# Expert loop: odd passes pick their token rows from SBUF with a one-hot matmul, and even passes keep the indirect gather

A Trainium2 kernel in raw Bass, reviewed for correctness before it was run.

## The reference

~~~python
import math
import jax, jax.numpy as jnp
from jax import lax
import numpy as np
D_MODEL = 1024
BATCH = 1
SEQ = 512
DEPTH = 2
HEAD_DIM = 64
N_TOK_HEADS = 12
TOK_W = N_TOK_HEADS * HEAD_DIM
N_MEM_HEADS = 4
MEM_W = N_MEM_HEADS * HEAD_DIM
MIX_W = TOK_W + MEM_W
N_MEM = 256
Q_BLOCK = 128
DECAY_LORA = 64
AAA_LORA = 64
GATE_LORA = 128
RWKV_SHIFT_W = 3 * TOK_W + DECAY_LORA + AAA_LORA + GATE_LORA
RWKV_IN_W = RWKV_SHIFT_W + MEM_W
FOX_IN_W = 4 * TOK_W + N_TOK_HEADS + MEM_W
N_EXPERTS = 64
TOP_K = 6
D_EXPERT = 256
D_SHARED = 256
ROUTED_SCALE = 2.5
EXPERT_BLOCK = 128
N_FOX_LAYERS = (DEPTH + 1) // 2
N_RWKV_LAYERS = DEPTH // 2
DEEPNORM_ALPHA = (2 * DEPTH) ** 0.25
DEEPNORM_BETA = (8 * DEPTH) ** -0.25
LN_EPS = 1e-5
GN_EPS = 64e-5
kernel_name = 'hybrid_fox_rwkv7_memxattn_moe_deepnorm'
def layer_norm(x, g, b):
    xf = x.astype(jnp.float32)
    mu = jnp.mean(xf, axis=-1, keepdims=True)
    var = jnp.mean(jnp.square(xf - mu), axis=-1, keepdims=True)
    return ((xf - mu) * lax.rsqrt(var + LN_EPS) * g + b).astype(x.dtype)
def token_shift(h):
    return jnp.pad(h[:, :-1], ((0, 0), (1, 0), (0, 0)))
def split_heads(t, n_heads):
    return t.reshape(t.shape[0], t.shape[1], n_heads, HEAD_DIM)
def memory_cross_attention(q_mem, k_mem, v_mem):
    B_, S_, _ = q_mem.shape
    q = split_heads(q_mem, N_MEM_HEADS)
    s = jnp.einsum('bshd,bmhd->bhsm', q, k_mem).astype(jnp.float32) * (HEAD_DIM ** -0.5)
    p = jax.nn.softmax(s, axis=-1).astype(v_mem.dtype)
    return jnp.einsum('bhsm,bmhd->bshd', p, v_mem).reshape(B_, S_, MEM_W)
def forgetting_attention(q, k, v, c):
    cT = jnp.swapaxes(c, 1, 2)
    scale = HEAD_DIM ** -0.5
    n_blocks = q.shape[1] // Q_BLOCK
    outs = []
    for blk in range(n_blocks):
        q0 = blk * Q_BLOCK
        q1 = q0 + Q_BLOCK
        s = jnp.einsum('bqhd,bkhd->bhqk', q[:, q0:q1], k[:, :q1]).astype(jnp.float32) * scale
        s = s + cT[:, :, q0:q1, None] - cT[:, :, None, :q1]
        causal = jnp.arange(q1)[None, :] <= jnp.arange(q0, q1)[:, None]
        s = jnp.where(causal, s, -jnp.inf)
        p = jax.nn.softmax(s, axis=-1).astype(v.dtype)
        outs.append(jnp.einsum('bhqk,bkhd->bqhd', p, v[:, :q1]))
    return jnp.concatenate(outs, axis=1)
def fox_mix(x, w_in, b_f):
    h = x @ w_in
    q, k, v, og, fl, q_mem = jnp.split(
        h, [TOK_W, 2 * TOK_W, 3 * TOK_W, 4 * TOK_W, 4 * TOK_W + N_TOK_HEADS], axis=-1)
    log_f = jax.nn.log_sigmoid((fl + b_f).astype(jnp.float32))
    c = jnp.cumsum(log_f, axis=1)
    o = forgetting_attention(split_heads(q, N_TOK_HEADS), split_heads(k, N_TOK_HEADS),
                             split_heads(v, N_TOK_HEADS), c)
    tok = o.reshape(x.shape[0], x.shape[1], TOK_W) * jax.nn.sigmoid(og)
    return tok.astype(x.dtype), q_mem
def wkv7_scan(r, w, k, v, a, b):
    B_, S_, H_, N_ = r.shape
    def step(state, inp):
        r_t, w_t, k_t, v_t, a_t, b_t = inp
        sa = jnp.einsum('bhij,bhj->bhi', state, a_t)
        state = (state * w_t[:, :, None, :] + sa[..., None] * b_t[:, :, None, :]
                 + v_t[..., None] * k_t[:, :, None, :])
        return state, jnp.einsum('bhij,bhj->bhi', state, r_t)
    xs = tuple(jnp.moveaxis(t, 1, 0) for t in (r, w, k, v, a, b))
    state0 = jnp.zeros((B_, H_, N_, N_), jnp.float32)
    _, y = lax.scan(step, state0, xs)
    return jnp.moveaxis(y, 0, 1)
def rwkv7_mix(x, w_in, mu, w0, w2, a0, a2, g2, k_k, k_a, r_k, lnx_g, lnx_b):
    B_, S_, _ = x.shape
    h = x @ w_in
    hs = h[..., :RWKV_SHIFT_W].astype(jnp.float32)
    hs = hs + mu * (token_shift(hs) - hs)
    r, k, v, wd, ad, gd = jnp.split(
        hs, [TOK_W, 2 * TOK_W, 3 * TOK_W, 3 * TOK_W + DECAY_LORA, 3 * TOK_W + DECAY_LORA + AAA_LORA], axis=-1)
    q_mem = h[..., RWKV_SHIFT_W:]
    w = -jax.nn.softplus(-(w0 + jnp.tanh(wd) @ w2)) - 0.5
    decay = jnp.exp(-jnp.exp(w))
    a = jax.nn.sigmoid(a0 + ad @ a2)
    g = jax.nn.sigmoid(gd) @ g2
    kk = split_heads(k * k_k, N_TOK_HEADS)
    kk = kk / jnp.maximum(jnp.sqrt(jnp.sum(kk * kk, axis=-1, keepdims=True)), 1e-12)
    k = k * (1.0 + (a - 1.0) * k_a)
    rh = split_heads(r, N_TOK_HEADS)
    kh = split_heads(k, N_TOK_HEADS)
    vh = split_heads(v, N_TOK_HEADS)
    ah = split_heads(a, N_TOK_HEADS)
    y = wkv7_scan(rh, split_heads(decay, N_TOK_HEADS), kh, vh, -kk, kk * ah)
    m = jnp.mean(y, axis=-1, keepdims=True)
    var = jnp.mean(jnp.square(y - m), axis=-1, keepdims=True)
    y = ((y - m) * lax.rsqrt(var + GN_EPS)).reshape(B_, S_, TOK_W) * lnx_g + lnx_b
    y = split_heads(y, N_TOK_HEADS) + jnp.sum(rh * kh * r_k, axis=-1, keepdims=True) * vh
    tok = y.reshape(B_, S_, TOK_W) * g
    return tok.astype(x.dtype), q_mem
def moe_ffn(x2, w_router, router_bias, w_gate, w_up, w_down, w_sh_gate, w_sh_up, w_sh_down):
    T = x2.shape[0]
    TK = T * TOP_K
    scores = jax.nn.sigmoid((x2 @ w_router).astype(jnp.float32))
    _, idx = lax.top_k(scores + router_bias.astype(jnp.float32), TOP_K)
    gate = jnp.take_along_axis(scores, idx, axis=1)
    gate = gate / jnp.sum(gate, axis=-1, keepdims=True) * ROUTED_SCALE
    e = idx.reshape(-1)
    tok = jnp.arange(TK, dtype=jnp.int32) // TOP_K
    gflat = gate.reshape(-1)
    counts = jnp.bincount(e, length=N_EXPERTS)
    padded = (counts + EXPERT_BLOCK - 1) // EXPERT_BLOCK * EXPERT_BLOCK
    ends = jnp.cumsum(padded)
    starts = ends - padded
    order = jnp.argsort(e)
    e_sorted = e[order]
    rank = jnp.arange(TK, dtype=jnp.int32) - (jnp.cumsum(counts) - counts)[e_sorted]
    dest = starts[e_sorted] + rank
    n_slots = TK + N_EXPERTS * EXPERT_BLOCK
    n_blocks = n_slots // EXPERT_BLOCK
    slot_tok = jnp.full((n_slots,), T, jnp.int32).at[dest].set(tok[order])
    slot_gate = jnp.zeros((n_slots,), jnp.float32).at[dest].set(gflat[order])
    block_exp = jnp.minimum(
        jnp.searchsorted(ends, jnp.arange(n_blocks, dtype=ends.dtype) * EXPERT_BLOCK, side='right'),
        N_EXPERTS - 1)
    x_pad = jnp.concatenate([x2, jnp.zeros((1, x2.shape[1]), x2.dtype)], axis=0)
    def body(acc, blk):
        tok_b, gate_b, eb = blk
        xb = x_pad[tok_b]
        hb = jax.nn.silu(xb @ w_gate[eb]) * (xb @ w_up[eb])
        yb = hb @ w_down[eb]
        return acc.at[tok_b].add((yb * gate_b[:, None]).astype(acc.dtype)), None
    acc, _ = lax.scan(body, jnp.zeros((T + 1, x2.shape[1]), x2.dtype),
                      (slot_tok.reshape(n_blocks, EXPERT_BLOCK),
                       slot_gate.reshape(n_blocks, EXPERT_BLOCK), block_exp))
    shared = (jax.nn.silu(x2 @ w_sh_gate) * (x2 @ w_sh_up)) @ w_sh_down
    return acc[:T] + shared
def setup_inputs(seed: int = 0) -> dict:
    key = jax.random.key(seed)
    ks = jax.random.split(key, 32)
    n = lambda k, shape: jax.random.normal(k, shape, jnp.float32)
    D = D_MODEL
    NF, NR = N_FOX_LAYERS, N_RWKV_LAYERS
    return {
        'x': n(ks[0], (BATCH, SEQ, D)),
        'mem': n(ks[1], (BATCH, N_MEM, D)),
        'mem_ln_g': 1.0 + 0.02 * n(ks[2], (D,)),
        'mem_ln_b': 0.02 * n(ks[3], (D,)),
        'w_mem_kv': n(ks[4], (D, 2 * MEM_W)) * D ** -0.5,
        'fox_w_in': n(ks[5], (NF, D, FOX_IN_W)) * D ** -0.5,
        'fox_b_f': 2.0 + 0.5 * n(ks[6], (NF, N_TOK_HEADS)),
        'rwkv_w_in': n(ks[7], (NR, D, RWKV_IN_W)) * D ** -0.5,
        'rwkv_mu': jax.random.uniform(ks[8], (NR, RWKV_SHIFT_W), jnp.float32),
        'rwkv_w0': -2.0 + 1.5 * n(ks[9], (NR, TOK_W)),
        'rwkv_w2': n(ks[10], (NR, DECAY_LORA, TOK_W)) * 0.5 * DECAY_LORA ** -0.5,
        'rwkv_a0': 0.5 * n(ks[11], (NR, TOK_W)),
        'rwkv_a2': n(ks[12], (NR, AAA_LORA, TOK_W)) * 0.5 * AAA_LORA ** -0.5,
        'rwkv_g2': n(ks[13], (NR, GATE_LORA, TOK_W)) * GATE_LORA ** -0.5,
        'rwkv_k_k': 1.0 + 0.1 * n(ks[14], (NR, TOK_W)),
        'rwkv_k_a': 1.0 + 0.1 * n(ks[15], (NR, TOK_W)),
        'rwkv_r_k': 0.1 * n(ks[16], (NR, N_TOK_HEADS, HEAD_DIM)),
        'rwkv_lnx_g': 1.0 + 0.02 * n(ks[17], (NR, TOK_W)),
        'rwkv_lnx_b': 0.02 * n(ks[18], (NR, TOK_W)),
        'w_out': n(ks[19], (DEPTH, MIX_W, D)) * MIX_W ** -0.5 * DEEPNORM_BETA,
        'ln1_g': 1.0 + 0.02 * n(ks[20], (DEPTH, D)),
        'ln1_b': 0.02 * n(ks[21], (DEPTH, D)),
        'w_router': n(ks[22], (DEPTH, D, N_EXPERTS)) * D ** -0.5,
        'router_bias': 0.01 * n(ks[23], (DEPTH, N_EXPERTS)),
        'w_exp_gate': n(ks[24], (DEPTH, N_EXPERTS, D, D_EXPERT)) * D ** -0.5,
        'w_exp_up': n(ks[25], (DEPTH, N_EXPERTS, D, D_EXPERT)) * D ** -0.5,
        'w_exp_down': n(ks[26], (DEPTH, N_EXPERTS, D_EXPERT, D)) * D_EXPERT ** -0.5 * DEEPNORM_BETA,
        'w_sh_gate': n(ks[27], (DEPTH, D, D_SHARED)) * D ** -0.5,
        'w_sh_up': n(ks[28], (DEPTH, D, D_SHARED)) * D ** -0.5,
        'w_sh_down': n(ks[29], (DEPTH, D_SHARED, D)) * D_SHARED ** -0.5 * DEEPNORM_BETA,
        'ln2_g': 1.0 + 0.02 * n(ks[30], (DEPTH, D)),
        'ln2_b': 0.02 * n(ks[31], (DEPTH, D)),
    }
def reference(x, mem, mem_ln_g, mem_ln_b, w_mem_kv, fox_w_in, fox_b_f, rwkv_w_in, rwkv_mu,
              rwkv_w0, rwkv_w2, rwkv_a0, rwkv_a2, rwkv_g2, rwkv_k_k, rwkv_k_a, rwkv_r_k,
              rwkv_lnx_g, rwkv_lnx_b, w_out, ln1_g, ln1_b, w_router, router_bias,
              w_exp_gate, w_exp_up, w_exp_down, w_sh_gate, w_sh_up, w_sh_down, ln2_g, ln2_b):
    B_, S_, D = x.shape
    kv = layer_norm(mem, mem_ln_g, mem_ln_b) @ w_mem_kv
    k_mem = split_heads(kv[..., :MEM_W], N_MEM_HEADS)
    v_mem = split_heads(kv[..., MEM_W:], N_MEM_HEADS)
    for i in range(DEPTH):
        j = i // 2
        if i % 2 == 0:
            tok, q_mem = fox_mix(x, fox_w_in[j], fox_b_f[j])
        else:
            tok, q_mem = rwkv7_mix(x, rwkv_w_in[j], rwkv_mu[j], rwkv_w0[j], rwkv_w2[j], rwkv_a0[j],
                                   rwkv_a2[j], rwkv_g2[j], rwkv_k_k[j], rwkv_k_a[j], rwkv_r_k[j],
                                   rwkv_lnx_g[j], rwkv_lnx_b[j])
        mem_out = memory_cross_attention(q_mem, k_mem, v_mem)
        mixed = jnp.concatenate([tok, mem_out.astype(tok.dtype)], axis=-1) @ w_out[i]
        x = layer_norm(DEEPNORM_ALPHA * x + mixed, ln1_g[i], ln1_b[i])
        ffn = moe_ffn(x.reshape(B_ * S_, D), w_router[i], router_bias[i], w_exp_gate[i], w_exp_up[i],
                      w_exp_down[i], w_sh_gate[i], w_sh_up[i], w_sh_down[i]).reshape(B_, S_, D)
        x = layer_norm(DEEPNORM_ALPHA * x + ffn, ln2_g[i], ln2_b[i])
    return x
_drawn_inputs = setup_inputs
def setup_inputs(seed=0):
    import zlib
    import numpy as np
    out = dict(_drawn_inputs(seed))
    spreads = {}
    factors = {'mem_ln_g': 5.24,
     'rwkv_w2': 3.202,
     'rwkv_k_k': 2.849,
     'rwkv_lnx_g': 4.712,
     'rwkv_lnx_b': 4.843}
    for name, (base, spread) in spreads.items():
        noise = np.random.default_rng([zlib.crc32(name.encode()), seed]).standard_normal(out[name].shape)
        drawn = base * np.exp(spread * noise) if base else spread * noise
        out[name] = __import__('jax').numpy.asarray(drawn.astype(out[name].dtype))
    for name, factor in factors.items():
        out[name] = (out[name] * factor).astype(out[name].dtype)
    return out
~~~

## The kernel before

This version passed the check below.

Parts that the change does not touch are left out, as marked.

~~~python
from contextlib import ExitStack
import numpy as np
import concourse.bass as bass
from concourse import mybir
F32, BF16, I32, U32 = mybir.dt.float32, mybir.dt.bfloat16, mybir.dt.int32, mybir.dt.uint32
ALU, ACT, AX = mybir.AluOpType, mybir.ActivationFunctionType, mybir.AxisListType
P = 128
D = 1024
T = 512
NT = T // P
KD = D // P
DEPTH = 2
HD = 64
NH = 12
NMH = 4
TOKW = NH * HD
MEMW = NMH * HD
NMEM = 256
E = 64
TOPK = 6
FE = 256
SLOTS = 64
PAIRS = E // 2
EXTRA = T // SLOTS - 1
MAX_PASSES = PAIRS + T * TOPK // SLOTS
NOBODY = 4096
PASS_STEPS = 2
BY_VECTOR = 3
BY_TENSOR = TOPK - BY_VECTOR
FIXED = 4
SORTED_PAIRS = PAIRS - FIXED // 2
ROUNDS = 5
ROUTED_SCALE = 2.5
ALPHA = (2 * DEPTH) ** 0.25
LN_EPS = 1e-5
BW = 32
BLOCKS = P // BW
GN_EPS = 64e-5
class Names:
    pass
class Chain:
    def __init__(self, eng, sem, start=0):
        self.eng, self.sem, self.n = eng, sem, start
    def inc(self, ins):
        ins.then_inc(self.sem, 1)
        self.n = self.n + 1
        return ins
    def __call__(self, ins):
        self.inc(ins)
        self.eng.wait_ge(self.sem, self.n)
class Phase(ExitStack):
# ... lines 52 to 54 left out
    def sem(self, name):
        self.sems.append(self.nc.alloc_semaphore(name=name))
# ... lines 57 to 65 left out
def constants(K, scope):
    nc = K.nc
    def sb(name, shape, dt=F32):
        return scope.enter_context(nc.sbuf_tensor(name, shape, dt))
# ... lines 70 to 92 left out
    K.gates = sb("gates", [P, NT, TOPK])
    K.plan_pair = sb("plan_pair", [1, MAX_PASSES + 4], I32)
    K.plan_level = sb("plan_level", [1, MAX_PASSES + 4], I32)
    K.plan_slot = sb("plan_slot", [1, MAX_PASSES + 4], I32)
    K.plan_end = sb("plan_end", [1, PAIRS], I32)
    K.plan_turns = sb("plan_turns", [1, 1], I32)
    K.plan_expert = sb("plan_expert", [1, E], I32)
    scratch = sb("iota_scratch", [P, T], I32)
    K.constants_made = scope.enter_context(nc.semaphore("constants_made"))
    def make(pool):
# ... lines 103 to 157 left out
class SharedDown:
    def __init__(self, K, L):
        self.room = scope = ExitStack()
        self.hidden = scope.enter_context(K.nc.sbuf_tensor(f"sh_h{L}", [P, 2, T], F32, side="right"))
        self.w = scope.enter_context(K.nc.sbuf_tensor(f"w_shd{L}", [P, 2, D], F32, side="right"))
        self.src = K.in_["w_sh_down"][L].rearrange("(j p) d -> p j d", p=P)
        self.loaded = scope.enter_context(K.nc.semaphore(f"w_shd{L}_loaded"))
    def load(self, eng):
        eng.dma_start(self.w[:], self.src).then_inc(self.loaded, 16)
def routed_experts_tables(K, L, shared):
    nc, X, XT, ident = K.nc, K.X, K.XT, K.ident
    B = K.banks
    with Phase(nc) as scope:
        def sb(name, shape, dt=F32):
            return scope.enter_context(nc.sbuf_tensor(f"{name}{L}", shape, dt))
# ... lines 173 to 182 left out
        top_f = sb("top_f", [P, NT, 8])
        hot = sb("hot", [P, NT * TOPK, E])
        hot_w = sb("hot_w", [P, NT * TOPK, E])
        mask = sb("mask", [P, NT, E])
# ... lines 187 to 220 left out
        with nc.Block() as block:
            @block.sync
            def _(sp):
# ... lines 224 to 227 left out
                shared.load(sp)
                sp.dma_start(K.x_rows.rearrange("(t p) d -> p t d", p=P), X[:]).then_inc(stored, 16)
                for i in range(2):
                    for m in range(3):
# ... lines 232 to 235 left out
            def _(pe):
                for k in range(KD):
                    if k >= 4:
                        pe.wait_ge(xt_a if k % 2 == 0 else xt_d, (k - 4) // 2 + 1)
                    for t in range(NT):
                        last = pe.transpose(B[k % 4][:, t * P:(t + 1) * P], K.Xk[:, t, k, :], ident[:])
                    last.then_inc(turned, 1)
                pe.wait_ge(loaded, 32)
# ... lines 244 to 296 left out
            def _(dve):
# ... lines 298 to 311 left out
                step(dve.tensor_copy(top_f[:], top_at[:]))
                hot4 = hot[:].rearrange("p (t j) e -> p t j e", t=NT)
                hotw4 = hot_w[:].rearrange("p (t j) e -> p t j e", t=NT)
                for t in range(NT):
# ... lines 316 to 360 left out
                step(dve.tensor_scalar_add(K.rank[:, :, 0:E], K.rank[:, :, 0:E], -1.0))
                cnt = B[5][:, NT * E:(NT + 1) * E].rearrange("p (i a) -> p i a", a=2)
                step(dve.tensor_reduce(most[:, :, 0], cnt, AX.X, ALU.max))
                step(dve.tensor_tensor(over[:], most[:].to_broadcast([P, PAIRS, EXTRA]), K.levels[:].unsqueeze(1).to_broadcast([P, PAIRS, EXTRA]), ALU.is_gt))
                step(dve.tensor_reduce(n_extra[:], over[:], AX.X, ALU.add))
                step(dve.tensor_scalar_add(n_extra[:], n_extra[:], 1.0))
                step(dve.tensor_tensor_scan(end[:], n_extra[:], n_extra[:], 0.0, ALU.add, ALU.bypass))
                step(dve.tensor_scalar(turn[:], K.iota_s[:, 0:MAX_PASSES].rearrange("p (k u) -> p k u", u=2)[:, :, 0],
                                       end[:, PAIRS - 1:PAIRS], None, ALU.is_lt))
                step(dve.tensor_reduce(gsum[:, 0, :], turn[:], AX.X, ALU.add))
                step.inc(dve.tensor_copy(K.plan_turns[:], gsum[0:1, 0, :]))
                step(dve.scalar_tensor_tensor(gsum[:, 1, :], gsum[:, 0, :], 2.0, end[:, PAIRS - 1:PAIRS], ALU.mult, ALU.subtract))
                step(dve.tensor_scalar(end[:, 1:PAIRS], end[:, 1:PAIRS], gsum[:, 1, :], None, ALU.add))
                step.inc(dve.tensor_copy(K.plan_end[:], end[0:1, :]))
                number = K.slot_cols[:, 0, 0, 0:1]
                step(dve.tensor_tensor(ended[:], end[:, 0:PAIRS - 1], number.to_broadcast([P, PAIRS - 1]), ALU.is_le))
                step(dve.tensor_reduce(plan[:, 0:1], ended[:], AX.X, ALU.add))
                step(dve.tensor_reduce(evens[:], ended[:, 0:PAIRS - 1:2], AX.X, ALU.add))
                step(dve.scalar_tensor_tensor(plan[:, 1:2], evens[:], 2.0, plan[:, 0:1], ALU.mult, ALU.subtract))
                step(dve.tensor_tensor(ended[:], ended[:], end[:, 0:PAIRS - 1], ALU.mult))
                step(dve.tensor_reduce(plan[:, 2:3], ended[:], AX.X, ALU.max))
                step(dve.tensor_tensor(plan[:, 2:3], number, plan[:, 2:3], ALU.subtract))
                dve.tensor_scalar_min(plan[:, 2:3], plan[:, 2:3], float(EXTRA)).then_inc(planned, 1)
                shared_hidden(0)
                dve.wait_ge(plan_turned, 1)
                for q, table in enumerate((K.plan_pair, K.plan_slot, K.plan_level)):
                    step.inc(dve.tensor_copy(table[:], B[4][0:1, q * P:q * P + MAX_PASSES + 4]))
                shared_hidden(1)
def load_expert(K, sp, L, e, slot, a, m):
    name = ("w_exp_gate", "w_exp_up", "w_exp_down")[m]
    src = K.in_[name].rearrange("l e r c -> (l e) r c")[bass.ds(L * E + e, 1)]
    src = src.rearrange("e (p k) f -> p (e k f)", p=P)
    sp.dma_start(K.W[:, slot, a, m, :], src).then_inc(K.w_gu[slot] if m < 2 else K.w_dn[slot], 16)
def expert_loop(K, L, shared, out=None, next_weights=None):
    nc, B, ident = K.nc, K.banks, K.ident
    with Phase(nc) as scope:
        def sb(name, shape, dt=F32):
            return scope.enter_context(nc.sbuf_tensor(f"{name}{L}", shape, dt))
        def sem(name):
            return scope.sem(f"experts{L}_{name}")
        xt_room = K.XT[:].rearrange("p k t -> p (k t)")
        onehot = [sb(f"onehot{s}", [P, NT, 2, SLOTS], BF16) for s in range(2)]
        tok_f = [sb(f"tok_f{s}", [P, 1]) for s in range(2)]
        tok = [sb(f"tok{s}", [P, 1], I32) for s in range(2)]
        ahead = [sb(f"ahead{s}", [P, 3], I32) for s in range(2)]
        row = [sb(f"row{s}", [P, 1], I32) for s in range(2)]
        xg = [xt_room[:, s * D:(s + 1) * D] for s in range(2)]
        xt = [xt_room[:, (2 + s) * D:(3 + s) * D].rearrange("p (k t) -> p k t", k=KD) for s in range(2)]
        y = [sb(f"y{s}", [P, D]) for s in range(2)]
        sig, gu, h = sb("sig", [P, FE]), sb("gu", [P, FE]), sb("h", [P, FE])
        ht = sb("ht", [P, 2, P])
        ending = Combination(K, L, scope, shared, out, next_weights)
        slots = B[4][:, 0:4]
        gate, up = B[2][:, 0:FE], B[7][:, 0:FE]
        cleared = sem("cleared")
        onehot_made, slots_made, index_made = sem("onehot_made"), sem("slots_made"), sem("index_made")
        gathered = [sem("gathered0"), sem("gathered1")]
        x_turned, xt_a, xt_d = sem("x_turned"), sem("xt_a"), sem("xt_d")
        gate_done, gate_up_done, sigmoid_done, hidden_done = sem("gate_done"), sem("gate_up_done"), sem("sigmoid_done"), sem("hidden_done")
        h_turned, ht_kept, down_done = sem("h_turned"), sem("ht_kept"), sem("down_done")
        y_a, y_d = sem("y_a"), sem("y_d")
        stored = [sem("stored0"), sem("stored1")]
        steps = sem("steps")
        def entry(eng, table, n, most):
            return eng.value_load(table[0:1, bass.ds(n, 1)] if not isinstance(n, int) else table[0:1, n:n + 1],
                                  min_val=0, max_val=most)
        def through(n, s):
            return 8 * (n - s) + 16
        def held(eng, value):
            return value if isinstance(value, int) else eng.to_reg(value)
        def loop(eng, body):
            for u in range(2):
                body(u, u)
            turns = eng.value_load(K.plan_turns[0:1, 0:1], min_val=PAIRS // 2, max_val=MAX_PASSES // 2)
            with eng.Fori(1, turns) as turn:
                for u in range(2):
                    body(turn * 2 + u, u)
        def one_hot(dve, s, n):
            pair, level = entry(dve, K.plan_pair, n, PAIRS - 1), entry(dve, K.plan_level, n, EXTRA)
            for t in range(NT):
                last = dve.tensor_tensor(
                    onehot[s][:, t], K.rank[:, t, bass.ds(pair * 2, 2)].unsqueeze(2).to_broadcast([P, 2, SLOTS]),
                    K.iota_s[:, bass.ds(level * SLOTS, SLOTS)].unsqueeze(1).to_broadcast([P, 2, SLOTS]), ALU.is_equal)
            last.then_inc(onehot_made, 1)
        def slot_rows(pe, s, n):
            pair = entry(pe, K.plan_pair, n, PAIRS - 1)
            wait_from(pe, index_made, n)
            pe.wait_ge(onehot_made, n + 1)
            for t in range(NT):
                last = pe.matmul(slots, onehot[s][:, t].rearrange("p a s -> p (a s)"),
                                 K.slot_cols[:, t, bass.ds(pair, 1), :].rearrange("p i c -> p (i c)"),
                                 start=(t == 0), stop=(t == NT - 1))
            last.then_inc(slots_made, 1)
        def index_rows(dve, s, dst, n, step):
            dve.wait_ge(slots_made, n + 1)
            wait_from(dve, gathered[s], through(n - 2, s))
            step(dve.tensor_scalar(tok_f[s][:], slots[:, 0:1], float(NOBODY), slots[:, 1:2], ALU.add, ALU.add))
            dve.tensor_copy(tok[s][:], tok_f[s][:])
            for a in range(2):
                half = slice(64 * a, 64 * a + 64)
                last = dve.tensor_tensor(dst[half, :], slots[half, 2 + a:3 + a], tok_f[s][half, :], ALU.add)
            last.then_inc(index_made, 1)
        def gather(pool, s, n):
            value = held(pool, n + 1)
            pool.wait_ge(cleared, 1)
            pool.wait_ge(index_made, value)
            pool.indirect_dma_start(out=xg[s], out_offset=None, in_=K.x_rows,
                                    in_offset=bass.IndirectOffsetOnAxis(ap=tok[s][:], axis=0),
                                    bounds_check=T - 1, oob_is_err=False).then_inc(gathered[s], 16)
        def turn_x(pe, s, n):
            pe.wait_ge(gathered[s], through(n, s))
            xk = xg[s].rearrange("p (q k) -> p k q", k=KD)
            for k in range(KD):
                ins = pe.transpose(B[k // 4][:, (k % 4) * P:(k % 4 + 1) * P], xk[:, k, :], ident[:])
                if k % 4 == 3:
                    ins.then_inc(x_turned, 1)
        def keep_xt(eng, s, n, half):
            eng.wait_ge(x_turned, 2 * n + 1 + half)
            dst = xt_room[:, (2 + s) * D + half * 512:(2 + s) * D + half * 512 + 512]
            if half == 0:
                eng.activation(dst, B[0][:], ACT.Copy).then_inc(xt_a, 1)
            else:
                eng.tensor_copy(dst, B[1][:]).then_inc(xt_d, 1)
        def gate_up(pe, s, n, pair, w):
            pe.wait_ge(K.w_gu[w], pair * 32 + (K.w_gu_base + 64 - 32 * w))
            pe.wait_ge(xt_a, n + 1)
            pe.wait_ge(xt_d, n + 1)
            wait_from(pe, hidden_done, n)
            for m, done in ((0, gate_done), (1, gate_up_done)):
                for k in range(KD):
                    for a in range(2):
                        last = pe.matmul((gate, up)[m][64 * a:64 * a + 64, :], xt[s][:, k, 64 * a:64 * a + 64],
                                         K.W[:, w, a, m, k * FE:(k + 1) * FE], start=(k == 0), stop=(k == KD - 1))
                last.then_inc(done, 1)
        def sigmoid(act, n):
            wait_from(act, hidden_done, n)
            act.wait_ge(gate_done, n + 1)
            act.activation(sig[:], gate, ACT.Sigmoid).then_inc(sigmoid_done, 1)
        def hidden(dve, n, step):
            dve.wait_ge(sigmoid_done, n + 1)
            step(dve.tensor_tensor(gu[:], sig[:], gate, ALU.mult))
            dve.wait_ge(gate_up_done, n + 1)
            dve.tensor_tensor(h[:], gu[:], up, ALU.mult).then_inc(hidden_done, 1)
        def turn_h(pe, n):
            pe.wait_ge(hidden_done, n + 1)
            hk = h[:].rearrange("p (q j) -> p j q", j=2)
            for j in range(2):
                last = pe.transpose(B[3][:, j * P:(j + 1) * P], hk[:, j, :], ident[:])
            last.then_inc(h_turned, 1)
        def keep_ht(dve, n):
            dve.wait_ge(h_turned, n + 1)
            dve.tensor_copy(ht[:].rearrange("p j t -> p (j t)"), B[3][:, 0:2 * P]).then_inc(ht_kept, 1)
        def down(pe, n, pair, w):
            pe.wait_ge(K.w_dn[w], pair * 16 + (K.w_dn_base + 32 - 16 * w))
            pe.wait_ge(ht_kept, n + 1)
# ... lines 516 to 522 left out
                                         K.W[:, w, a, 2, at:at + 512], start=(j == 0), stop=(j == 1))
                last.then_inc(down_done, 1)
        def keep_y(eng, s, n, half):
            wait_from(eng, stored[s], through(n - 2, s))
            eng.wait_ge(down_done, 2 * n + 1 + half)
            dst = y[s][:, half * 512:half * 512 + 512]
            if half == 0:
                eng.activation(dst, B[5][:], ACT.Copy).then_inc(y_a, 1)
            else:
                eng.tensor_copy(dst, B[6][:]).then_inc(y_d, 1)
        def scatter(pool, s, n):
            value = held(pool, n + 1)
            pool.wait_ge(cleared, 1)
            pool.wait_ge(y_a, value)
            pool.wait_ge(y_d, value)
            pool.indirect_dma_start(out=K.y_rows, out_offset=bass.IndirectOffsetOnAxis(ap=row[s][:], axis=0),
                                    in_=y[s][:], in_offset=None,
                                    bounds_check=TOPK * T - 1, oob_is_err=False).then_inc(stored[s], 16)
        with nc.Block() as block:
            @block.sync
            def _(sp):
                def refill(i, slot):
                    passes = sp.value_load(K.plan_end[0:1, bass.ds(i, 1)], min_val=1, max_val=MAX_PASSES)
                    experts = [sp.value_load(K.plan_expert[0:1, bass.ds(2 * i + 4 + a, 1)], min_val=0, max_val=E - 1) for a in range(2)]
                    used, used2 = held(sp, passes), held(sp, passes * 2)
                    sp.wait_ge(gate_done, 1)
                    sp.wait_ge(gate_done, used)
                    for a in range(2):
                        load_expert(K, sp, L, experts[a], slot, a, 0)
                    sp.wait_ge(gate_up_done, 1)
                    sp.wait_ge(gate_up_done, used)
                    for a in range(2):
                        load_expert(K, sp, L, experts[a], slot, a, 1)
                    sp.wait_ge(down_done, 2)
                    sp.wait_ge(down_done, used2)
                    for a in range(2):
                        load_expert(K, sp, L, experts[a], slot, a, 2)
                with sp.Fori(0, PAIRS // 2 - 1) as turn:
                    for u in range(2):
                        refill(turn * 2 + u, u)
                ending.load(sp)
            @block.gpsimd
            def _(pool):
                pool.memset(xg[0], 0.0)
                pool.memset(xg[1], 0.0).then_inc(cleared, 1)
                pool.wait_ge(cleared, 1)
                gather(pool, 0, 0)
                gather(pool, 1, 1)
                def one_pass(n, u):
                    read = held(pool, 2 * (n + 1))
                    pool.wait_ge(cleared, 1)
                    pool.wait_ge(x_turned, read)
                    gather(pool, u, n + 2)
                    scatter(pool, u, n)
                loop(pool, one_pass)
                turns = pool.value_load(K.plan_turns[0:1, 0:1], min_val=PAIRS // 2, max_val=MAX_PASSES // 2)
                all_stored, all_gathered = held(pool, turns * 16), held(pool, turns * 16 + 16)
                for s in range(2):
                    pool.wait_ge(cleared, 1)
                    pool.wait_ge(stored[s], all_stored)
                    pool.wait_ge(gathered[s], all_gathered)
                pool.memset(tok_f[0][:], 0.0).then_inc(ending.y_stored, 1)
            @block.tensor
            def _(pe):
                for n in range(3):
                    slot_rows(pe, n % 2, n)
                turn_x(pe, 0, 0)
                def one_pass(n, u):
                    pair, slot = entry(pe, K.plan_pair, n, PAIRS - 1), entry(pe, K.plan_slot, n, 1)
                    def from_slot(w):
                        gate_up(pe, u, n, pair, w)
                        turn_x(pe, 1 - u, n + 1)
                        turn_h(pe, n)
                        slot_rows(pe, 1 - u, n + 3)
                        down(pe, n, pair, w)
                    with pe.If(slot > 0):
                        from_slot(1)
                    with pe.Else():
                        from_slot(0)
                loop(pe, one_pass)
                ending.products(pe)
            @block.scalar
            def _(act):
                keep_xt(act, 0, 0, 0)
                def one_pass(n, u):
                    sigmoid(act, n)
                    keep_xt(act, 1 - u, n + 1, 0)
                    keep_y(act, u, n, 0)
                loop(act, one_pass)
                ending.scale(act)
            @block.vector
            def _(dve):
                step = Chain(dve, steps)
                one_hot(dve, 0, 0)
                one_hot(dve, 1, 1)
                for n in range(3):
                    index_rows(dve, n % 2, ahead[1][:, n:n + 1], n, step)
                    if n < 2:
                        one_hot(dve, n % 2, n + 2)
                keep_xt(dve, 0, 0, 1)
                start = step.n
                def one_pass(n, u):
                    step = Chain(dve, steps, start + n * PASS_STEPS)
                    hidden(dve, n, step)
                    keep_xt(dve, 1 - u, n + 1, 1)
                    keep_ht(dve, n)
                    wait_from(dve, stored[u], through(n - 2, u))
                    dve.wait_ge(index_made, n + 3)
                    dve.tensor_copy(row[u][:], ahead[1 - u][:, 0:1])
                    dve.tensor_copy(ahead[u][:, 0:2], ahead[1 - u][:, 1:3])
                    index_rows(dve, 1 - u, ahead[u][:, 2:3], n + 3, step)
                    one_hot(dve, u, n + 4)
                    keep_y(dve, u, n, 1)
                loop(dve, one_pass)
                ending.sums(dve)
    shared.room.close()
class Combination:
    def __init__(self, K, L, scope, shared, out, next_weights):
        def sb(name, shape):
            return scope.enter_context(K.nc.sbuf_tensor(f"{name}{L}", shape, F32))
        def sem(name):
            return scope.sem(f"combine{L}_{name}")
        self.K, self.shared, self.out, self.next_weights = K, shared, out, next_weights
        self.rows = K.arena.rearrange("p (t j d) -> p t j d", t=NT, j=TOPK)
        self.y = K.y_rows.rearrange("(j t p) d -> t p j d", j=TOPK, p=P)
        self.diagonal = sb("diagonal", [P, NT, BY_TENSOR, P])
        self.loaded_v = [sem(f"rows_v{t}") for t in range(NT)]
        self.loaded_t = [sem(f"rows_t{t}") for t in range(NT)]
        self.added, self.diagonals, self.summed, self.scaled, self.y_stored = (
            sem(n) for n in ("added", "diagonals", "summed", "scaled", "y_stored"))
        self.ln = LayerNorm(K, scope, f"ln2_{L}", K.in_["ln2_g"][L:L + 1, :], K.in_["ln2_b"][L:L + 1, :])
        self.tiles = TileTurner(K, scope, f"combine_tiles{L}", K.banks) if out is None else None
    def load(self, sp):
        K, ln = self.K, self.ln
        ln.load(sp)
        if self.next_weights is not None:
            self.next_weights.begin(sp)
        sp.wait_ge(self.y_stored, 1)
        for t in range(NT):
            sp.dma_start(self.rows[:, t, 0:BY_VECTOR], self.y[t][:, 0:BY_VECTOR]).then_inc(self.loaded_v[t], 16)
            sp.dma_start(self.rows[:, t, BY_VECTOR:TOPK], self.y[t][:, BY_VECTOR:TOPK]).then_inc(self.loaded_t[t], 16)
        if self.out is not None:
            for t in range(NT):
                sp.wait_ge(ln.done, 2 * (t + 1))
                sp.dma_start(self.out[0, t * P:(t + 1) * P, :], K.X[:, t, :]).then_inc(K.out_stored, 16)
            sp.wait_ge(K.out_stored, 16 * NT)
    def products(self, pe):
        B, shared = self.K.banks, self.shared
        pe.wait_ge(self.scaled, 1)
        pe.wait_ge(self.diagonals, 1)
        pe.wait_ge(shared.loaded, 16)
        for t in range(NT):
            for half in range(2):
                for j in range(2):
                    pe.matmul(B[2 * t + half][:], shared.hidden[:, j, t * P:(t + 1) * P], shared.w[:, j, half * 512:(half + 1) * 512],
                              start=(j == 0), stop=False)
        pe.wait_ge(self.diagonals, NT * BY_TENSOR)
        for t in range(NT):
            pe.wait_ge(self.loaded_t[t], 16)
            for half in range(2):
                for j in range(BY_TENSOR):
                    last = pe.matmul(B[2 * t + half][:], self.diagonal[:, t, j, :],
                                     self.rows[:, t, BY_VECTOR + j, half * 512:(half + 1) * 512],
                                     start=False, stop=(j == BY_TENSOR - 1))
                last.then_inc(self.summed, 1)
            if self.tiles is not None and t:
# ... lines 689 to 691 left out
    def sums(self, dve):
        K, X, B = self.K, self.K.X, self.K.banks
# ... lines 694 to 710 left out
    def scale(self, act):
        K = self.K
# ... lines 713 to 722 left out
class LayerNorm:
    def __init__(self, K, scope, name, g, b):
        nc = K.nc
        self.src = (g, b)
        self.g = scope.enter_context(nc.sbuf_tensor(f"{name}_g", [P, D], F32))
        self.b = scope.enter_context(nc.sbuf_tensor(f"{name}_b", [P, D], F32))
        self.stats = scope.enter_context(nc.sbuf_tensor(f"{name}_stats", [P, 2, 6], F32))
        self.mv = scope.enter_context(nc.sbuf_tensor(f"{name}_mv", [P, 2], F32))
        self.rstd = scope.enter_context(nc.sbuf_tensor(f"{name}_rstd", [P, 1], F32))
# ... lines 732 to 739 left out
    def normalize(self, dve, x, t):
# ... lines 741 to 746 left out
        step(dve.reciprocal(self.rstd[:], self.rstd[:]))
        ins = dve.tensor_scalar(x, x, self.mv[:, 0:1], self.rstd[:], ALU.subtract, ALU.mult)
        ins.then_inc(self.normal, 1)
        dve.wait_ge(self.normal, t + 1)
        if t == 0:
# ... lines 752 to 758 left out
class TileTurner:
# ... lines 760 to 764 left out
    def turn(self, pe, ln, t):
        pe.wait_ge(ln.done, 2 * t + 2)
        for half in range(2):
            bank = self.banks[2 * t + half]
            for q in range(4):
                last = pe.transpose(bank[:, q * P:(q + 1) * P], self.K.Xk[:, t, 4 * half + q, :], self.K.ident[:])
            last.then_inc(self.turned, 1)
    def parts(self, t, half):
# ... lines 773 to 805 left out
WC = 256
def fox_layer(K, L, j, make_constants):
# ... lines 808 to 814 left out
    HK = HD + 1
# ... lines 816 to 822 left out
    NM = NMEM // P
    M = room[:, 0:NM * D].rearrange("p (t d) -> p t d", t=NM)
    MT = room[:, NM * D:NM * D + KD * NMEM].rearrange("p (k t) -> p k t", k=KD)
    w_in = K.in_["fox_w_in"][j].rearrange("(p k) n -> p k n", k=KD)
    with Phase(nc) as scope:
        def sb(name, shape, dt=F32):
            return scope.enter_context(nc.sbuf_tensor(name, shape, dt))
        def sem(name):
            return scope.sem(f"foxin_{name}")
        NB = 4
# ... lines 833 to 852 left out
        MEM_AT = 8
        with nc.Block() as block:
# ... lines 855 to 976 left out
            def _(dve):
# ... lines 978 to 980 left out
                for t in range(NM):
                    ln.normalize(dve, M[:, t, :], t)
                for n in keep(dve, 1, False, kept_d):
                    if n == MEM_AT:
                        mem_turner.copy_odd(dve)
# ... lines 986 to 994 left out
                    if n == 6:
                        dve.wait_ge(c_made, 1)
                        dve.tensor_scalar_mul(cT[:], B[1][0:NH, :], -1.0).then_inc(c_kept, 1)
    pairs = [("tok", i) for i in range(NH // 2)] + [("mem", i) for i in range(NMH // 2)]
    with ExitStack() as scope:
        w_out = OutWeights(K, scope, L)
        attention(K, L, pairs, dict(qT=qT, kT=kT, v=v, sgT=sgT, qmT=qmT, probT=probT), w_out)
        output_projection(K, L, w_out)
class BlockSolver:
# ... lines 1004 to 1008 left out
    def take_room(self, scope):
        def sb(n, size):
            return scope.enter_context(self.K.nc.sbuf_tensor(f"solver_{n}{self.name}", [self.rows, size], F32, side="right"))
# ... lines 1012 to 1058 left out
def attention(K, L, pairs, d, w_out, solvers=None, bases=None, first_chunk=None):
    nc, B = K.nc, K.banks
    with Phase(nc) as scope:
        def sb(nm, shape, dt=F32):
            return scope.enter_context(nc.sbuf_tensor(f"att{L}_{nm}", shape, dt))
# ... lines 1064 to 1066 left out
        N, NP, PER = len(units), len(pairs), 2 * NT
        BUFS, AHEAD = 4, 3
        blocks = max(NT if kind == "tok" else NMEM // P for kind, i in pairs)
        prob = [sb(f"prob{s}", [P, blocks * P]) for s in range(BUFS)]
        probT = [d["probT"] if s == 0 and "probT" in d else sb(f"probT{s}", [P, 2, blocks, T])[:] for s in range(2)]
# ... lines 1072 to 1077 left out
        def n_blocks(n):
            j, t, e = units[n]
            return t + 1 if pairs[j][0] == "tok" else NMEM // P
        def pair_blocks(j):
            return NT if pairs[j][0] == "tok" else NMEM // P
        with nc.Block() as block:
            @block.sync
# ... lines 1085 to 1100 left out
            def _(pe):
                def scores(n):
# ... lines 1103 to 1107 left out
                    bank = B[n % 3]
                    if kind == "tok":
                        pe.matmul(bank[:, 0:w], d["qT"][:, h, t * P:(t + 1) * P], d["kT"][:, h, 0:w],
                                  start=True, stop=False, skip_group_check=True)
                        last = pe.matmul(bank[:, t * P:(t + 1) * P], K.ident16[:], K.causal[:], start=False, stop=True, skip_group_check=True)
                    else:
                        last = pe.matmul(bank[:, 0:w], d["qmT"][:, h, t * P:(t + 1) * P], K.k_memT[:, h, :], start=True, stop=True)
# ... lines 1115 to 1122 left out
                def weigh(j, b):
                    kind, i = pairs[j]
                    if b == 0:
                        pe.wait_ge(kept, PER * (j + 1))
                        if j >= 2:
                            pe.wait_ge(out, j - 1)
                    val = d["v"] if kind == "tok" else K.v_mem
                    q0 = b * P if kind == "tok" else 0
                    for e in range(2):
                        h = 2 * i + e
# ... lines 1133 to 1172 left out
            def _(dve):
                step = Chain(dve, steps)
                def leave(j):
                    kind, i = pairs[j]
                    dve.wait_ge(weighed, j + 1)
                    o = B[6 + j % 2][:]
                    if kind == "tok":
                        dve.tensor_tensor(K.XT[:, i, :], o, d["sgT"][:, i, :], ALU.mult).then_inc(out, 1)
                    else:
# ... lines 1182 to 1210 left out
class OutWeights:
    def __init__(self, K, scope, L):
        self.src = K.in_["w_out"][L].rearrange("(k p) n -> p k n", p=P)
        self.tile = scope.enter_context(K.nc.sbuf_tensor(f"w_out{L}", [P, KD, D], F32))
        self.loaded = scope.enter_context(K.nc.semaphore(f"w_out{L}_loaded"))
        self.row_loaded = [scope.enter_context(K.nc.semaphore(f"w_out{L}_row{k}_loaded")) for k in range(KD)]
    def load(self, eng):
        eng.dma_start(self.tile[:], self.src).then_inc(self.loaded, 16)
    def load_by_rows(self, eng):
        for k in range(KD):
            eng.dma_start(self.tile[:, k, :], self.src[:, k, :]).then_inc(self.row_loaded[k], 16)
def output_projection(K, L, w_out, by_rows=False):
    nc, B, X = K.nc, K.banks, K.X
    with Phase(nc) as scope:
# ... lines 1225 to 1270 left out
TILES = TOKW // P
N_VEC = 20 + 5 * TILES
WBUFS = 2
IN_ORDER = (9, 0, 3, 6, 1, 4, 7, 2, 5, 8, 10)
MU, W0, A0, KK, KA, RK = 0, 20, 26, 32, 38, 44
GROUPS, GH = 3, 4
def rwkv_layer(K, L, j, finish_last):
# ... lines 1278 to 1285 left out
    R = Names()
# ... lines 1287 to 1300 left out
    with ExitStack() as outer:
        def sbo(name, shape, dt=F32):
            return outer.enter_context(nc.sbuf_tensor(f"rwkv_{name}", shape, dt))
# ... lines 1304 to 1309 left out
        with Phase(nc) as scope:
            def sb(name, shape, dt=F32):
                return scope.enter_context(nc.sbuf_tensor(f"rwkv_{name}", shape, dt))
# ... lines 1313 to 1330 left out
class RwkvWeights:
    def __init__(self, K, scope, R, j, g2):
        def sb(name, shape):
            return scope.enter_context(K.nc.sbuf_tensor(f"rin_{name}", shape, F32))
# ... lines 1335 to 1356 left out
def rwkv_inputs(K, R, j, weights, qmT, solvers):
    nc, B = K.nc, K.banks
    with Phase(nc) as scope:
        def sb(name, shape, dt=F32):
            return scope.enter_context(nc.sbuf_tensor(f"rin_{name}", shape, dt))
# ... lines 1362 to 1382 left out
        AR = R.AR.rearrange("p (i c) (x t) -> p i c x t", i=TILES, x=2)
# ... lines 1384 to 1632 left out
def rwkv_chunks(K, R, j, g2, bases, attend):
    nc, B = K.nc, K.banks
    with Phase(nc) as scope:
        def sb(name, shape, dt=F32):
            return scope.enter_context(nc.sbuf_tensor(f"rck_{name}", shape, dt))
        def sem(name):
            return scope.sem(f"rck_{name}")
        W = [R.W[:, s * NH:(s + 1) * NH, :] for s in range(2)]
        Tm, Xm, QT6 = R.Tm, R.Xm, R.QT6
        QT5 = sb("QT5", [P, NH, P])
        A = sb("A", [P, NH, 3 * P])
# ... lines 1644 to 1657 left out
        BR, KA_, KR = slice(0, P), slice(P, 2 * P), slice(2 * P, 3 * P)
        EVEN, ODD, STATE = 5, 6, 7
        OUT = (3, 4)
# ... lines 1661 to 1758 left out
        Z, U = sb("Z", [P, NH, HD]), sb("U", [P, NH, HD])
        S = [sb(f"S{s}", [P, TILES, HD]) for s in range(2)]
# ... lines 1761 to 1769 left out
        with nc.Block() as block:
# ... lines 1771 to 1808 left out
            def _(pe):
# ... lines 1810 to 1839 left out
                def z(c):
# ... lines 1841 to 1844 left out
                    for h in range(NH):
                        i, p = heads(h)
                        last = pe.matmul(slot(h), A[:, h, KA_], R.V[:, c, h * HD:(h + 1) * HD], start=True, stop=(c == 0))
                        if c:
                            last = pe.matmul(slot(h), ARv[p, i, c, 0:P], S[c % 2][p, i, :], start=False, stop=True)
                    last.then_inc(z_made, 1)
                def u(c):
# ... lines 1852 to 2091 left out
def shared_state(nc, scope, ins):
    def sb(name, shape, dt=F32):
        return scope.enter_context(nc.sbuf_tensor(name, shape, dt))
    def sem(name):
        return scope.enter_context(nc.semaphore(name))
    K = Names()
    K.nc, K.in_ = nc, ins
    K.banks = [scope.enter_context(nc.psum_tensor(f"bank{i}", [P, 512], F32)) for i in range(8)]
    K.X = sb("X", [P, NT, D])
    K.XT = sb("XT", [P, KD, T])
    K.Xk = K.X[:].rearrange("p t (q k) -> p t k q", k=KD)
    K.W = sb("W", [P, 2, 2, 3, KD * FE])
    K.arena = K.W[:].rearrange("p a b c d -> p (a b c d)")
    K.k_memT = sb("k_memT", [HD, NMH, NMEM])
    K.v_mem = sb("v_mem", [P, NMEM // P, MEMW])
    K.x_rows = nc.dram_tensor("x_rows", [T, D], F32).ap()
    K.y_rows = nc.dram_tensor("y_rows", [TOPK * T, D], F32).ap()
    K.blocks_in = nc.dram_tensor("blocks_in", [NH, NT, BLOCKS, BW, BW], F32).ap()
    K.blocks_out = nc.dram_tensor("blocks_out", [NT, BLOCKS, BW, NH, BW], F32).ap()
# ... lines 2111 to 2115 left out
def decoder_trunk(nc, ins, out):
    with ExitStack() as scope:
        K = shared_state(nc, scope, ins)
# ... lines 2119 to 2128 left out
_INS = ["x", "mem", "mem_ln_g", "mem_ln_b", "w_mem_kv", "fox_w_in", "fox_b_f", "rwkv_w_in", "rwkv_mu", "rwkv_w0",
# ... lines 2130 to 2132 left out
def kernel(**inputs):
# ... lines 2134 to 2136 left out
    from concourse.bass_utils import run_bass_kernel_spmd as _run
    nc = _bacc.Bacc("TRN2", target_bir_lowering=False, num_devices=1)
    arrays, aps = {}, {}
    for name in _INS:
        a = _np.ascontiguousarray(inputs[name])
        arrays[f"in_{name}_dram"] = a
        aps[name] = nc.dram_tensor(f"in_{name}_dram", a.shape, _mybir.dt.from_np(a.dtype), kind="ExternalInput").ap()
    out = nc.dram_tensor("out_dram", (1, T, D), F32, kind="ExternalOutput").ap()
# ... lines 2145 to 2148 left out
~~~

## The change

The change halves the number of indirect gathers in the expert loop. Even passes still fetch token rows from `x_rows` by DMA and transpose them. Odd passes multiply the resident activations `K.Xk` by an fp32 copy of the one-hot matrix, which gives the gathered and already transposed rows in PSUM in one step. The gather buffer, the token index and the gather semaphore become single, and a `hot` tile with a `hot_made` semaphore carries the one-hot matrix to the tensor engine.

~~~diff
--- before.py
+++ after.py
@@ -400,22 +400,23 @@
             return scope.sem(f"experts{L}_{name}")
         xt_room = K.XT[:].rearrange("p k t -> p (k t)")
         onehot = [sb(f"onehot{s}", [P, NT, 2, SLOTS], BF16) for s in range(2)]
         tok_f = [sb(f"tok_f{s}", [P, 1]) for s in range(2)]
-        tok = [sb(f"tok{s}", [P, 1], I32) for s in range(2)]
+        tok = sb("tok", [P, 1], I32)
         ahead = [sb(f"ahead{s}", [P, 3], I32) for s in range(2)]
         row = [sb(f"row{s}", [P, 1], I32) for s in range(2)]
-        xg = [xt_room[:, s * D:(s + 1) * D] for s in range(2)]
+        xg = xt_room[:, 0:D]
         xt = [xt_room[:, (2 + s) * D:(3 + s) * D].rearrange("p (k t) -> p k t", k=KD) for s in range(2)]
         y = [sb(f"y{s}", [P, D]) for s in range(2)]
         sig, gu, h = sb("sig", [P, FE]), sb("gu", [P, FE]), sb("h", [P, FE])
         ht = sb("ht", [P, 2, P])
+        hot = sb("hot_rows", [P, NT, P])
         ending = Combination(K, L, scope, shared, out, next_weights)
         slots = B[4][:, 0:4]
         gate, up = B[2][:, 0:FE], B[7][:, 0:FE]
         cleared = sem("cleared")
         onehot_made, slots_made, index_made = sem("onehot_made"), sem("slots_made"), sem("index_made")
-        gathered = [sem("gathered0"), sem("gathered1")]
+        gathered, hot_made = sem("gathered"), sem("hot_made")
         x_turned, xt_a, xt_d = sem("x_turned"), sem("xt_a"), sem("xt_d")
         gate_done, gate_up_done, sigmoid_done, hidden_done = sem("gate_done"), sem("gate_up_done"), sem("sigmoid_done"), sem("hidden_done")
         h_turned, ht_kept, down_done = sem("h_turned"), sem("ht_kept"), sem("down_done")
         y_a, y_d = sem("y_a"), sem("y_d")
@@ -436,8 +437,10 @@
                 for u in range(2):
                     body(turn * 2 + u, u)
         def one_hot(dve, s, n):
             pair, level = entry(dve, K.plan_pair, n, PAIRS - 1), entry(dve, K.plan_level, n, EXTRA)
+            if s:
+                wait_from(dve, hot_made, n - 1)
             for t in range(NT):
                 last = dve.tensor_tensor(
                     onehot[s][:, t], K.rank[:, t, bass.ds(pair * 2, 2)].unsqueeze(2).to_broadcast([P, 2, SLOTS]),
                     K.iota_s[:, bass.ds(level * SLOTS, SLOTS)].unsqueeze(1).to_broadcast([P, 2, SLOTS]), ALU.is_equal)
@@ -452,25 +455,40 @@
                                  start=(t == 0), stop=(t == NT - 1))
             last.then_inc(slots_made, 1)
         def index_rows(dve, s, dst, n, step):
             dve.wait_ge(slots_made, n + 1)
-            wait_from(dve, gathered[s], through(n - 2, s))
+            if s == 0:
+                wait_from(dve, gathered, through(n - 2, s))
             step(dve.tensor_scalar(tok_f[s][:], slots[:, 0:1], float(NOBODY), slots[:, 1:2], ALU.add, ALU.add))
-            dve.tensor_copy(tok[s][:], tok_f[s][:])
+            if s == 0:
+                dve.tensor_copy(tok[:], tok_f[s][:])
             for a in range(2):
                 half = slice(64 * a, 64 * a + 64)
                 last = dve.tensor_tensor(dst[half, :], slots[half, 2 + a:3 + a], tok_f[s][half, :], ALU.add)
             last.then_inc(index_made, 1)
-        def gather(pool, s, n):
+        def gather(pool, n):
             value = held(pool, n + 1)
             pool.wait_ge(cleared, 1)
             pool.wait_ge(index_made, value)
-            pool.indirect_dma_start(out=xg[s], out_offset=None, in_=K.x_rows,
-                                    in_offset=bass.IndirectOffsetOnAxis(ap=tok[s][:], axis=0),
-                                    bounds_check=T - 1, oob_is_err=False).then_inc(gathered[s], 16)
+            pool.indirect_dma_start(out=xg, out_offset=None, in_=K.x_rows,
+                                    in_offset=bass.IndirectOffsetOnAxis(ap=tok[:], axis=0),
+                                    bounds_check=T - 1, oob_is_err=False).then_inc(gathered, 16)
+        def keep_hot(dve, n):
+            dve.wait_ge(onehot_made, n + 1)
+            dve.tensor_copy(hot[:], onehot[1][:].rearrange("p t a s -> p t (a s)")).then_inc(hot_made, 2)
+        def pick_x(pe, n):
+            pe.wait_ge(hot_made, n + 1)
+            for k in range(KD):
+                for t in range(NT):
+                    ins = pe.matmul(B[k // 4][:, (k % 4) * P:(k % 4 + 1) * P], K.Xk[:, t, k, :], hot[:, t, :],
+                                    start=(t == 0), stop=(t == NT - 1))
+                if k % 4 == 3:
+                    ins.then_inc(x_turned, 1)
         def turn_x(pe, s, n):
-            pe.wait_ge(gathered[s], through(n, s))
-            xk = xg[s].rearrange("p (q k) -> p k q", k=KD)
+            if s:
+                return pick_x(pe, n)
+            pe.wait_ge(gathered, through(n, s))
+            xk = xg.rearrange("p (q k) -> p k q", k=KD)
             for k in range(KD):
                 ins = pe.transpose(B[k // 4][:, (k % 4) * P:(k % 4 + 1) * P], xk[:, k, :], ident[:])
                 if k % 4 == 3:
                     ins.then_inc(x_turned, 1)
@@ -562,26 +580,25 @@
                         refill(turn * 2 + u, u)
                 ending.load(sp)
             @block.gpsimd
             def _(pool):
-                pool.memset(xg[0], 0.0)
-                pool.memset(xg[1], 0.0).then_inc(cleared, 1)
+                pool.memset(xg, 0.0).then_inc(cleared, 1)
                 pool.wait_ge(cleared, 1)
-                gather(pool, 0, 0)
-                gather(pool, 1, 1)
+                gather(pool, 0)
                 def one_pass(n, u):
-                    read = held(pool, 2 * (n + 1))
-                    pool.wait_ge(cleared, 1)
-                    pool.wait_ge(x_turned, read)
-                    gather(pool, u, n + 2)
+                    if u == 0:
+                        read = held(pool, 2 * (n + 1))
+                        pool.wait_ge(cleared, 1)
+                        pool.wait_ge(x_turned, read)
+                        gather(pool, n + 2)
                     scatter(pool, u, n)
                 loop(pool, one_pass)
                 turns = pool.value_load(K.plan_turns[0:1, 0:1], min_val=PAIRS // 2, max_val=MAX_PASSES // 2)
                 all_stored, all_gathered = held(pool, turns * 16), held(pool, turns * 16 + 16)
                 for s in range(2):
                     pool.wait_ge(cleared, 1)
                     pool.wait_ge(stored[s], all_stored)
-                    pool.wait_ge(gathered[s], all_gathered)
+                pool.wait_ge(gathered, all_gathered)
                 pool.memset(tok_f[0][:], 0.0).then_inc(ending.y_stored, 1)
             @block.tensor
             def _(pe):
                 for n in range(3):
@@ -616,8 +633,10 @@
                 one_hot(dve, 0, 0)
                 one_hot(dve, 1, 1)
                 for n in range(3):
                     index_rows(dve, n % 2, ahead[1][:, n:n + 1], n, step)
+                    if n == 1:
+                        keep_hot(dve, 1)
                     if n < 2:
                         one_hot(dve, n % 2, n + 2)
                 keep_xt(dve, 0, 0, 1)
                 start = step.n
@@ -625,8 +644,10 @@
                     step = Chain(dve, steps, start + n * PASS_STEPS)
                     hidden(dve, n, step)
                     keep_xt(dve, 1 - u, n + 1, 1)
                     keep_ht(dve, n)
+                    if u == 0:
+                        keep_hot(dve, n + 3)
                     wait_from(dve, stored[u], through(n - 2, u))
                     dve.wait_ge(index_made, n + 3)
                     dve.tensor_copy(row[u][:], ahead[1 - u][:, 0:1])
                     dve.tensor_copy(ahead[u][:, 0:2], ahead[1 - u][:, 1:3])
~~~

## The check

The check is the build for the chip, then a run in the instruction-level simulator with its race detector on. The run must end, and the outputs must be finite and agree with the reference within bounds. The ways it can end:

A. it passes
B. a data race: two accesses to the same memory (SBUF, PSUM or DRAM) that nothing orders, a PSUM bank conflict among them
C. a semaphore race: a wait that different increments can meet, or an increment or clear that is not ordered with a wait and can change what the wait sees
D. deadlock or hang: instructions wait on each other for ever, whether the build finds the cycle, the simulator stops, or the run times out
E. NaN or inf turns up in an output or on the way
F. wrong values: finite, but they differ from the reference by more than the check allows
G. a read of memory that was never written or still holds another tile's data, or an access out of bounds
H. the build refuses the kernel: no space, an operand or instruction that the hardware rules do not allow, or a check of the builder such as low-precision accumulation
I. the chip stops the program with an error

## The review, before the run

**`hot`, written by Vector and read by Tensor.** `keep_hot(n)` adds 2 to `hot_made`, and only odd n occur. After n=1 the value is 2, after n=3 it is 4, and in general it is n+1. `pick_x` waits for exactly `n + 1`.

`pick_x(1)` in pass 0 uses the prologue copy. `pick_x(n+1)` in a later even pass n uses the copy made in pass n-2.

For reuse, pass n overwrites `hot` with n+3 after `keep_xt(dve, 1 - u, n + 1, 1)`. That call waits for `x_turned >= 2n+4`, which is the last matmul of `pick_x(n+1)`. This is safe.

**`onehot[1]`.** At `keep_hot(n+3)` in even pass n, the tile holds the one-hot made in pass n-1 by `one_hot(dve, 1, (n-1)+4)`, so the content is right. The prologue makes n=3 for pass 0.

`onehot_made` stands at n+4 there, and the wait is n+4. The next overwrite, `one_hot(1, m)`, waits for `hot_made >= m-1`, which `keep_hot(m-2)` supplies. The Tensor read in `slot_rows(m-2)` is still covered by `slots_made` in `index_rows`.

**`gathered` and `tok`.** There is one gather in the prologue and one per turn, so the total is 16·(turns+1). That matches `turns * 16 + 16`. `through(n, 0)` is 16, 32, 48 for n = 0, 2, 4, which is right for one semaphore.

`tok` is rewritten only for even n, after `through(n-2, 0)`. `xg` is refilled after `x_turned >= 2n+2`, when its transpose is done. Two gathers are never in flight together.

**`tok_f[1]`.** The odd path no longer waits on a gather. Its earlier reads are still ordered by `dve.wait_ge(index_made, n + 3)` in every pass. The final `pool.memset(tok_f[0][:], 0.0)` is still ordered behind `stored[1]`, hence behind the last `y_d`, which follows the last `index_rows`.

**`K.X` is now read during the loop.** `ending.scale(act)` may write it. The last pick is n = 2·turns-1. Scalar's last `keep_xt` waits for `x_turned >= 4·turns+1`, an increment Tensor makes after that pick. Vector's `ending.sums` comes after a wait for 4·turns+2. Both orders hold.

**PSUM.** `pick_x` writes `B[0]` and `B[1]` after `gate_up` has waited for `xt_a` and `xt_d >= n+1`, so the previous readers have left. Four groups share a bank, but each finishes before the next `start`. As the Trainium skill's PSUM page states, that start clears bits and not data, so finished columns survive. `x_turned` still rises by 2 per pass.

**Layout and numerics.** `K.Xk[:, t, k, :]` as stationary gives [q, slot], the same as transposing `xk[:, k, :]`. Token t·128+p matches the `x_rows` order, and slot column a·64+s matches `xt`. Each column has at most one 1.0, so the sum is the row itself. An empty slot gives zero, and its result is still dropped by the scatter bounds check. Both operands are fp32.

**Deadlock.** Prologue: `index_rows(1)`, `keep_hot(1)`, then `one_hot(1, 3)` waits for `hot_made >= 2`, already issued. `index_rows(2)` waits for gather 0, which needs only `index_made >= 1`. In the loop, gather n+2 needs `index_made >= n+3`, supplied before pass n. No cycle is found.

**`steps`.** `keep_hot` does not use the chain, so two steps per pass still holds.

**Least trust.** `hot = sb("hot_rows", [P, NT, P])` adds 2 KiB per partition while the second gather slot in `XT` goes unused. By rough count the layer-0 loop already holds `K.W` (96 KiB), `X` and `XT` (32), `y`, layer-norm vectors, shared weights and possibly the next layer's weights. The slack against about 208 KiB cannot be read from the shown lines. The other doubt is `.then_inc(hot_made, 2)` on a compute instruction, where every other visible compute increment is 1. Either would be refused at build.

Chances: A 78%, B 4%, C 2%, D 3%, E 1%, F 2%, G 1%, H 8%, I 1%.

Forecast: A

## The result

The version passed the check. It also gave the right result on a Trainium2 chip.

## An earlier try

An earlier version of this change failed with a data race:

~~~text
RaceCondition: Single-core race (core 0)
WRITE(onehot10) without proper synchronization with prior op READ(onehot10) which is DVE instruction #389, but this WRITE is only synchronized with DVE instructions through #386.
Prior Instruction I-4687 : DVE TensorCopy out=[dt.float32@hot_rows0_set:[[512, 128], [1, 512]]] in=[dt.bfloat16@onehot10_set:[[512, 128], [1, 512]]]  update:S[experts0_hot_made]+=2
Current Instruction I-4706 : DVE TensorTensor out=[dt.bfloat16@onehot10_set:[[512, 128], [1, 128]]] in=[dt.float32@rank_set:R[DVE_tmp_4711][[256, 128], [1, 2], [0, 64]], dt.float32@iota_s_set:R[DVE_tmp_4717][[512, 128], [0, 2], [1, 64]]] op=AluOpType.is_equal 
~~~

From that version to this one:

~~~diff
--- before.py
+++ after.py
@@ -432,18 +432,20 @@
         def loop(eng, body):
             for u in range(2):
                 body(u, u)
             turns = eng.value_load(K.plan_turns[0:1, 0:1], min_val=PAIRS // 2, max_val=MAX_PASSES // 2)
             with eng.Fori(1, turns) as turn:
                 for u in range(2):
                     body(turn * 2 + u, u)
         def one_hot(dve, s, n):
             pair, level = entry(dve, K.plan_pair, n, PAIRS - 1), entry(dve, K.plan_level, n, EXTRA)
+            if s:
+                wait_from(dve, hot_made, n - 1)
             for t in range(NT):
                 last = dve.tensor_tensor(
                     onehot[s][:, t], K.rank[:, t, bass.ds(pair * 2, 2)].unsqueeze(2).to_broadcast([P, 2, SLOTS]),
                     K.iota_s[:, bass.ds(level * SLOTS, SLOTS)].unsqueeze(1).to_broadcast([P, 2, SLOTS]), ALU.is_equal)
             last.then_inc(onehot_made, 1)
         def slot_rows(pe, s, n):
             pair = entry(pe, K.plan_pair, n, PAIRS - 1)
             wait_from(pe, index_made, n)
             pe.wait_ge(onehot_made, n + 1)
~~~

## Which parts matter

Each of these was run through the same check:

- the change without its part at lines 566 to 583 (from `pool.memset(xg[0], 0.0)`) of the kernel before: was refused by the build ("AssertionError: ap=AP(tensor=SBTensorHandle(name='XT', shape=VecI64([128, 8, 512]), dtype=dt.float32, base_partition=0, manual_sbuf_range=None, manual_base_name=None, donated_from=None), offset=0, ap=[[1, 1024]], const_val=None, runtime_checks=(), dep_tracking_offset=None) /   line 1340, in rwkv_layer: finish_last(weights) /   line 2146, in <lambda>: rwkv_layer(K, L, L // 2, lambda weights: expert_loop(K, L - 1, shared, None, weights))")

## Why

The earlier try shows one fragile place. Its tool text names a read of `onehot[1]` by `keep_hot`'s copy (DVE instruction #389) and a write of the same tile by `one_hot`. That write was synchronized with Vector only through #386. Both instructions sit on one engine, so program order alone did not satisfy the detector.

The prologue fits those numbers. `index_rows(1)` has one stepped instruction, whose completion is waited for, then two unstepped `tensor_tensor` instructions. `keep_hot(dve, 1)` is the third after the stepped one, and `one_hot(dve, 1, 3)` follows directly. The `onehot_made` wait in `keep_hot` covers the making of the one-hot that the copy reads and gives no cover for the copy itself. This match of spacing is an inference; the tool does not name the site.

The shown difference between that try and this version is `if s:` with `wait_from(dve, hot_made, n - 1)`. For n=3 it needs 2, which `keep_hot(1)` gives through `.then_inc(hot_made, 2)`. In odd pass n, `one_hot(dve, 1, n+4)` needs n+3. `keep_hot` in the preceding even pass was called with n+2 and leaves exactly n+3.

Inside the loop, the stepped instruction of `index_rows` already lies between that copy and the overwrite. The prologue therefore looks like the only place that depends on the new wait. A version with the wait only there was not run.

The tile `hot` crosses from Vector to Tensor. `pick_x(n)` waits for `hot_made` at n+1, which only the copy for that odd pass supplies. In even pass n, `keep_hot(n+3)` stands after `keep_xt(dve, 1 - u, n + 1, 1)`. That call waits for `x_turned` at 2n+4, the end of `pick_x(n+1)`. Placed before `keep_xt`, the copy could overwrite `hot` while Tensor still reads it (not run). With an increment of 1, `hot_made` would be 1 after the first copy. The wait for 2 in `one_hot(1, 3)` would then stop Vector (not run).

The single gather buffer holds by count. `gather(pool, n + 2)` waits for `x_turned` at 2(n+1), when the transposes of pass n are done. There is one prologue gather and one per turn, so `gathered` ends at 16·(turns+1). That equals `turns * 16 + 16`, and `through(n, 0)` gives 16, 32, 48 for n = 0, 2, 4.

The run with the `gpsimd` part left out was refused with an assertion on an `XT` access pattern of 1024 elements in one dimension. The old code indexes `xg[0]`, but `xg` is no longer a list, so the index drops the partition dimension. This shows only that the parts belong together. It says nothing about the order of the gathers.

`K.X` is now read until the last `pick_x`. Vector reaches `ending.sums` only after its final `keep_xt` waits for 4·turns+2, and Scalar waits for 4·turns+1. Tensor makes both increments after that pick.

The values hold because a one-hot column with a single 1.0 selects one fp32 row, and a zero column gives zeros where the row is later dropped. The PSUM groups in one bank run one after another. As the Trainium skill's PSUM page says, a group's first matmul clears status bits and leaves finished data in place.

The check passing also closes the question of space for `hot_rows`. Not settled are whether the picked rows are bit-exact and how far the result lies from the bounds.

## On a chip

The simulator leaves open whether real timing and the real fp32 one-hot matmul behave as modelled; the chip run of this version gave the right result. Whether the earlier try would have gone wrong on a chip was not run: the Trainium skill's VectorE page measures stale same-engine reads after writes, but shows no measurement for a write after a read.

## The review in hindsight

The forecast was right, and the deciding step is in the review: "The next overwrite, `one_hot(1, m)`, waits for `hot_made >= m-1`, which `keep_hot(m-2)` supplies." That is the very wait the earlier try lacked, checked with the correct count. The deadlock paragraph then confirmed it for the prologue, with `one_hot(1, 3)` needing 2.

The least trust went to the space for `hot_rows` and to the increment of 2 on a compute instruction. Both were reasonable doubts, since the lines shown do not settle them, and the build accepted both. The earlier try shows that a place that did need an added wait was the same-engine overwrite of `onehot[1]`. That does not make the review wrong, because it had already closed that place by a line of code.

## What to carry to other kernels

When a change adds a new reader of a reused tile, find the next writer and check that something waits for that read, even if both run on the same engine. Check the prologue apart from the loop, because waits that separate the two in the steady state may be missing there. When a list of buffers becomes a single one, recount the semaphore totals and change every place that still indexes it.
